# A change to a kernel

A Trainium2 kernel in Tile. Each change is traced through the code before it is run; then its result is given, and at the end why.

## The inputs

From the reference program:

~~~python
D_MODEL = 1024
BATCH = 1
SEQ = 1024
DEPTH = 2
CHUNK = 64
Q_BLOCK = 128
EPS = 1e-6
D_FF = 4 * D_MODEL
A_HEADS = 4
A_DQK = 128
A_DV = D_MODEL // A_HEADS
B_HEADS = 8
B_NOPE = 128
B_ROPE = 64
B_VDIM = D_MODEL // B_HEADS
B_QLORA = 384
B_KVLORA = 256
ROPE_THETA = 10000.0
N_A = DEPTH // 2
N_B = DEPTH - N_A
A_PROJ = A_HEADS * (2 * A_DQK + A_DV) + D_MODEL + 2 * A_HEADS
kernel_name = "yoco_mlstm_mla_hybrid"
~~~

The reference program's inputs, by name, type and shape:

~~~text
x: float32 [1, 1024, 1024]
c: float32 [1, 1024]
positions: int32 [1, 1024]
mod_w: float32 [2, 1024, 6144]
mod_b: float32 [2, 6144]
norm_g: float32 [2, 4, 1024]
ffn_w1: float32 [2, 1024, 4096]
ffn_w2: float32 [2, 4096, 1024]
a_w_in: float32 [1, 1024, 3080]
a_b_gates: float32 [1, 8]
a_head_norm: float32 [1, 4, 256]
a_w_out: float32 [1, 1024, 1024]
b_w_qa: float32 [1, 1024, 384]
b_q_norm: float32 [1, 384]
b_w_qb: float32 [1, 384, 1536]
b_w_o: float32 [1, 1024, 1024]
kv_mod_w: float32 [1024, 2048]
kv_mod_b: float32 [2048]
kv_norm: float32 [1024]
w_dkv: float32 [1024, 320]
kv_lora_norm: float32 [256]
w_ukv: float32 [256, 2048]
~~~

## The kernel

This version passes the check below. Parts that the changes do not touch are left out, as marked.

~~~python
from collections import deque
from contextlib import ExitStack
import numpy as np
import concourse.bass as bass
import concourse.tile as tile
from concourse import mybir
from concourse.masks import make_identity
F32 = mybir.dt.float32
F32R = mybir.dt.float32r
BF16 = mybir.dt.bfloat16
I32 = mybir.dt.int32
AF = mybir.ActivationFunctionType
ALU = mybir.AluOpType
AX = mybir.AxisListType
PSUM = bass.MemoryType.PSUM
DRAM = bass.MemoryType.DRAM
D = 1024
SEQ = 1024
P = 128
NT = SEQ // P
KD = D // P
DFF = 4096
NF = DFF // P
FG = 4
AH = 4
ADV = 256
BH = 8
NOPE = 128
ROPE = 64
QL = 384
KVL = 256
EPS = 1e-6
NEG = -1e30
UW = 1032
NU = 52
TC_ARGS = dict(schedule_with_timeline_sim=True)
RSQRT_MAGIC = float(0x5F3759DF - 2**22 - 2**31)
ROUND_MAGIC = 12582912.0
def _two_pi_pieces():
    rest, out = 2.0 * np.pi, []
    for bits in (9, 21, 33):
        c = np.floor(rest * 2.0**bits) / 2.0**bits if bits < 33 else float(np.float32(rest))
        out.append(float(c))
        rest -= c
    return out
def bcast(ap, n):
    return bass.AP(tensor=ap.tensor, offset=ap.offset, ap=[[0, P], [1, n]])
def finish(steps):
    while True:
        try:
            next(steps)
        except StopIteration as e:
            return e.value
class Trunk:
    def __init__(self, ctx, tc, out, T, stop=None, dbg=None):
        self.tc, self.nc, self.out, self.T = tc, tc.nc, out, T
        self.V, self.S, self.G, self.PE = tc.nc.vector, tc.nc.scalar, tc.nc.gpsimd, tc.nc.tensor
        self.dma = tc.nc.sync.dma_start
        e = ctx.enter_context
        self.cp = e(tc.tile_pool(name="const", bufs=1))
        self.up = e(tc.tile_pool(name="unit", bufs=NU))
        self.wp = e(tc.tile_pool(name="work", bufs=2))
        self.pp = e(tc.tile_pool(name="psum", bufs=1, space=PSUM))
        self.dp = e(tc.tile_pool(name="dram", bufs=1, space=DRAM))
        self.n = 0
        self.todo, self.loaded, self.ready = deque(), deque(), {}
        self.ahead, self.early = 2, 2
        self.stop, self.dbg = stop, dbg or {}
    def nm(self, s):
        self.n += 1
        return f"{s}_{self.n}"
    def U(self, s="u", dt=F32):
        return self.up.tile([P, UW], dt, tag="u", name=self.nm(s))
    def C(self, s, shape, dt=F32):
        return self.cp.tile(shape, dt, tag=s, name=s)
    def W(self, s, shape, dt=F32, bufs=None):
        return self.wp.tile(shape, dt, tag=s, name=self.nm(s), **({"bufs": bufs} if bufs else {}))
    def MM(self):
        return self.pp.tile([P, 1024], F32, tag="mm", name=self.nm("mm"), bufs=2)
    def SM(self):
        return self.pp.tile([P, 512], F32, tag="sm", name=self.nm("sm"), bufs=4)
    def split(self, hi, lo, src):
        self.S.copy(hi, src)
        self.V.tensor_tensor(out=lo, in0=src, in1=hi.bitcast(F32), op=ALU.subtract)
    def split_scaled(self, hi, lo, src):
        c = float(np.float32((NOPE + ROPE) ** -0.5))
        self.S.activation(hi, src, AF.Copy, scale=c)
        self.V.scalar_tensor_tensor(out=lo, in0=src, scalar=c, in1=hi.bitcast(F32), op0=ALU.mult, op1=ALU.subtract)
    def plan(self, key, parts, n, split=None):
        self.todo.append((key, parts, n, split))
    def _raw(self):
        key, parts, n, split = self.todo.popleft()
        raw = self.U("raw")
        for view, src in parts:
            self.dma(out=view(raw), in_=src)
        self.loaded.append((key, raw, n, split))
    def _split(self):
        if not self.loaded:
            self._raw()
        key, raw, n, split = self.loaded.popleft()
        hi, lo = self.U("whi", F32R), self.U("wlo", F32R)
        if split is None:
            self.split(hi[:, :n], lo[:, :n], raw[:, :n])
        else:
            split(hi, lo, raw)
        self.ready[key] = (hi, lo)
    def pump(self):
        while len(self.ready) < self.ahead and (self.todo or self.loaded):
            self._split()
        while len(self.loaded) < self.early and self.todo:
            self._raw()
    def take(self, key):
        while key not in self.ready:
            self._split()
        w = self.ready.pop(key)
        self.pump()
        return w
    def mm3(self, out, a, b, start, stop):
        mm = self.PE.matmul
        mm(out, a[0], b[0], start=start, stop=False)
        mm(out, a[0], b[1], start=False, stop=False)
        mm(out, a[1], b[0], start=False, stop=stop)
    def rsqrt(self, ssq, n, scale):
        V = self.V
        v, y, t = (self.W(f"rs{c}", [P, 4], bufs=8)[:, :n] for c in "vyt")
        V.tensor_scalar(out=v, in0=ssq, scalar1=0.5 * scale, scalar2=0.5 * EPS, op0=ALU.mult, op1=ALU.add)
        V.tensor_scalar(out=y.bitcast(I32), in0=v.bitcast(I32), scalar1=-0.5, scalar2=RSQRT_MAGIC, op0=ALU.mult, op1=ALU.add)
# ... lines 128 to 135 left out
    def rms(self, src, n, junk):
        ssq = self.W("ssq", [P, 1], bufs=8)
        self.S.activation(junk[:, :n], src, AF.Square, accum_out=ssq)
        return self.rsqrt(ssq, 1, 1.0 / n)
    def transposes(self, out, srcs):
        for j, s in enumerate(srcs):
            self.PE.transpose(out[: s.shape[-1], j * P : j * P + s.shape[0]], s, self.ident[: s.shape[0], : s.shape[0]])
    def consts(self):
        T, V, S, G, PE, dma = self.T, self.V, self.S, self.G, self.PE, self.dma
        rb = self.U("rows")
        rows = rb[:104, :P]
        dma(out=rows[96:104], in_=T["c"].rearrange("o (k p) -> (o k) p", p=P))
        dma(out=rows[0:64], in_=T["norm_g"].rearrange("l n (k p) -> (l n k) p", p=P))
        dma(out=rows[64:72], in_=T["kv_norm"].rearrange("(k p) -> k p", p=P))
        dma(out=rows[72:80], in_=T["a_head_norm"].rearrange("l h (k p) -> (l h k) p", p=P))
        dma(out=rows[80:96], in_=T["kv_mod_b"].rearrange("(k p) -> k p", p=P))
        brows = rb[:96, P : 2 * P]
        dma(out=brows, in_=T["mod_b"].rearrange("l (k p) -> (l k) p", p=P))
        self.ident = self.C("ident", [P, P])
        make_identity(self.nc, self.ident)
        self.ones = self.C("ones", [P, P])
        G.memset(self.ones, 1.0)
        cols = self.cols = self.C("cols", [P, 104])
        bcols = self.bcols = self.C("bcols", [P, 96])
        ps = self.SM()
        self.transposes(ps, [rows])
        V.tensor_copy(cols, ps[:, :104])
        ps = self.SM()
        self.transposes(ps, [brows])
        V.tensor_copy(bcols, ps[:, :96])
        self.cact = self.C("cact", [P, KD])
        S.activation(self.cact, cols[:, 96:104], AF.Sigmoid)
        V.tensor_tensor(out=self.cact, in0=self.cact, in1=cols[:, 96:104], op=ALU.mult)
        self.headg = cols[:, 72:80]
        self.mask = self.C("mask", [1, P + 64], BF16)
        G.memset(self.mask[:, :64], 1.0)
        G.memset(self.mask[:, 64:P], 0.0)
        G.memset(self.mask[:, P:], NEG)
        self.modcol = self.C("modcol", [P, 14, KD])
        self.modrows = self.dp.tile([14, KD, P], F32, name="modrows")
        self.kvg = self.C("kvg", [P, KVL])
        self.dma(out=self.kvg, in_=bcast(T["kv_lora_norm"], KVL))
        self.qg = self.C("qg", [P, QL])
        self.dma(out=self.qg, in_=bcast(T["b_q_norm"], QL))
    def normg(self, l, n):
        o = (l * 4 + n) * KD
        return self.cols[:, o : o + KD]
# ... lines 183 to 198 left out
        ps = self.SM()
# ... lines 200 to 202 left out
        self.V.tensor_tensor(out=col, in0=ps[:, :KD], in1=bcol, op=ALU.add)
# ... lines 204 to 207 left out
        ps = self.SM()
# ... lines 209 to 212 left out
    def layer_mod(self, l, j):
        kind = "bag"[j % 3]
        g = {1: 0, 2: 1, 4: 2, 5: 3}.get(j)
        o = (l * 6 + j) * KD
        return self.mod_row(
            l * 6 + j,
            self.T["mod_w"][l][:, j * D : (j + 1) * D],
            self.bcols[:, o : o + KD],
            kind,
            None if g is None else self.normg(l, g),
        )
    def kv_mod(self, j):
        return self.mod_row(
            12 + j,
            self.T["kv_mod_w"][:, j * D : (j + 1) * D],
            self.cols[:, 80 + j * KD : 88 + j * KD],
            "ba"[j],
            self.cols[:, 64:72],
        )
    def row(self, r):
        t = self.U("row")[:, :D]
        self.dma(out=t, in_=bcast(self.modrows[r], D))
        return t
    def modulated(self, x, a, b):
        h = self.U("h")[:, :D]
        r = self.rms(x, D, h)
        self.V.scalar_tensor_tensor(out=h, in0=x, scalar=r, in1=a, op0=ALU.mult, op1=ALU.mult)
        self.G.tensor_tensor(out=h, in0=h, in1=b, op=ALU.add)
        return h
    def hT_alloc(self):
        return [[None] * 4 for _ in range(2)]
    def hT_write(self, hT, tb, h):
        half, o = divmod(tb, 4)
        if hT[half][0] is None:
            hT[half] = [(self.U("hTh", F32R), self.U("hTl", F32R)) for _ in range(4)]
        for q in range(2):
            ps = self.SM()
            self.transposes(ps, [h[:, (4 * q + j) * P : (4 * q + j + 1) * P] for j in range(4)])
            for i in range(2):
                hi, lo = (
                    u[:, :1024].rearrange("p (k t) -> p k t", k=2)[:, :, o * P : (o + 1) * P] for u in hT[half][2 * q + i]
                )
                self.split(hi, lo, ps[:, i * 256 : (i + 1) * 256].rearrange("p (k t) -> p k t", k=2))
    @staticmethod
    def hT_half(hT, half, k):
        return tuple(u[:, (k % 2) * 512 : (k % 2) * 512 + 512] for u in hT[half][k // 2])
    @staticmethod
    def hT_tb(hT, tb, k):
        o = (k % 2) * 512 + (tb % 4) * P
        return tuple(u[:, o : o + P] for u in hT[tb // 4][k // 2])
    def tb_split(self, h):
        hi, lo = self.U("tbh", F32R), self.U("tbl", F32R)
        for q in range(2):
            ps = self.SM()
            self.transposes(ps, [h[:, (4 * q + j) * P : (4 * q + j + 1) * P] for j in range(4)])
            s = slice(q * 512, q * 512 + 512)
            self.split(hi[:, s], lo[:, s], ps)
        return hi, lo
    def proj_T(self, w, hT):
        ps = self.MM()
        for half in range(2):
            for k in range(KD):
                a = tuple(u[:, k * P : (k + 1) * P] for u in w)
                self.mm3(ps[:, half * 512 : half * 512 + 512], a, self.hT_half(hT, half, k), k == 0, k == KD - 1)
        return ps
    def plan_cols(self, key, src, c0):
        v = src[:, c0 : c0 + P].rearrange("(k p) c -> p k c", p=P)
        self.plan(key, [(lambda t: t[:, :D].rearrange("p (k c) -> p k c", k=KD), v)], D)
    def plan_rows(self, key, src, k):
        self.plan(key, [(lambda t: t[:, :D], src[k * P : (k + 1) * P, :])], D)
    def out_proj(self, aT, w):
        ps = self.MM()
        for dh in range(2):
            o = ps[:, dh * 512 : dh * 512 + 512]
            for k in range(KD):
                a = tuple(u[:, k * P : (k + 1) * P] for u in aT)
                self.mm3(o, a, tuple(u[:, dh * 512 : dh * 512 + 512] for u in w[k]), k == 0, k == KD - 1)
        return ps
    def residual(self, y, g, x):
        t = self.U("xn")[:, :D]
        r = self.rms(y, D, t)
        self.V.scalar_tensor_tensor(out=t, in0=y, scalar=r, in1=g, op0=ALU.mult, op1=ALU.mult)
        self.V.tensor_tensor(out=t, in0=t, in1=x, op=ALU.add)
        return t
    def load_x(self, src, tb):
        x = self.U("x")[:, :D]
        self.dma(out=x, in_=src[tb * P : (tb + 1) * P, :])
        return x
    def plan_mlp(self, l):
        w1, w2 = self.T["ffn_w1"][l], self.T["ffn_w2"][l]
        self.plan_cols(("up", l, 0), w1, 0)
        for fs in self.GROUPS:
            for f in fs:
                if f + 1 < NF:
                    self.plan_cols(("up", l, f + 1), w1, (f + 1) * P)
            for f in fs:
                self.plan_rows(("down", l, f), w2, f)
    GROUPS = [range(f, f + 2) for f in range(0, NF - 4, 2)] + [range(NF - 4, NF)]
    def mlp(self, l, hT, done, extra):
        y = [None] * NT
        us = {}
        def up(f):
            w = self.take(("up", l, f))
            ps = self.proj_T(w, hT)
            r = self.U("relu")[:, :D]
            self.S.activation(r, ps, AF.Relu)
            hi, lo = self.U("uh", F32R), self.U("ul", F32R)
            self.S.activation(hi[:, :D], r, AF.Square)
            self.V.tensor_tensor(out=r, in0=r, in1=r, op=ALU.mult)
            self.V.tensor_tensor(out=lo[:, :D], in0=r, in1=hi[:, :D].bitcast(F32), op=ALU.subtract)
            us[f] = (hi, lo)
        def down(fs):
            ws = {f: self.take(("down", l, f)) for f in fs}
            for tb in range(NT):
                ps = self.MM()
                for dh in range(2):
                    for f in fs:
                        a = tuple(u[:, tb * P : (tb + 1) * P] for u in us[f])
                        b = tuple(u[:, dh * 512 : dh * 512 + 512] for u in ws[f])
                        self.mm3(ps[:, dh * 512 : dh * 512 + 512], a, b, f == fs[0], f == fs[-1])
                if fs[0] == 0:
                    y[tb] = self.U("y")[:, :D]
                    self.S.copy(y[tb], ps)
                else:
                    self.V.tensor_tensor(out=y[tb], in0=y[tb], in1=ps, op=ALU.add)
                if fs[-1] == NF - 1:
                    done(tb, y[tb])
            for f in fs:
                del us[f]
        up(0)
        for fs in self.GROUPS:
            for f in fs:
                if f + 1 < NF:
                    up(f + 1)
                for _ in range(3):
                    next(extra, None)
            if fs[-1] == NF - 1:
                finish(extra)
                self.ahead, self.early = 0, 0
            down(fs)
    VP = 344
# ... lines 354 to 359 left out
                def view(lo, hi, n=n):
                    return lambda t: t[:, :n].rearrange("p (k c) -> p k c", c=self.VP)[:, :, lo:hi]
# ... lines 362 to 372 left out
    def layer_a(self):
        T, V, S, G, PE, dma = self.T, self.V, self.S, self.G, self.PE, self.dma
        x_in = T["x"].rearrange("o s d -> (o s) d")
        VP = self.VP
# ... lines 377 to 379 left out
        self.ahead, self.early = 0, 3
        self.pump()
        xs[1] = self.load_x(x_in, 1)
        hT = self.hT_alloc()
# ... lines 384 to 386 left out
        def proj_piece(w, tb):
            ps = self.SM()
            for k in range(KD):
                o = (k % 3) * VP
                b = tuple(u[:, o : o + VP] for u in w[k // 3])
                self.mm3(ps[:, :VP], self.hT_tb(hT, tb, k), b, k == 0, k == KD - 1)
            return ps
        def put_v(tb, v0, ps, c0, n):
            vv = vext[tb].rearrange("p (h e) -> p h e", h=AH)
            done = 0
            while done < n:
                h, e = divmod(v0 + done, ADV)
                m = min(n - done, ADV - e)
                S.copy(vv[:, h, e : e + m], ps[:, c0 + done : c0 + done + m])
                done += m
        def norm(tb):
            x = xs.pop(tb)
            if tb + 2 < NT:
                xs[tb + 2] = self.load_x(x_in, tb + 2)
            self.hT_write(hT, tb, self.modulated(x, arow, brow))
        def values(w, tb):
            ps = proj_piece(w, tb)
            V.tensor_copy(gi.rearrange("p (h c) -> p h c", c=NT)[:, :, tb], ps[:, 0:4])
            V.tensor_copy(gf.rearrange("p (h c) -> p h c", c=NT)[:, :, tb], ps[:, 4:8])
            vext[tb] = self.U("vext")
            vv = vext[tb].rearrange("p (h e) -> p h e", h=AH)
            G.memset(vv[:, :, 256:257], 1.0)
            G.memset(vv[:, :, 257:258], 0.0)
            put_v(tb, 0, ps, 8, VP - 8)
        self.ahead, self.early = 0, 0
        w = [self.take(("v", 0, g)) for g in range(3)]
        for tb in range(NT + 1):
# ... lines 419 to 432 left out
        self.ahead = 2
        def qk(c, scale):
            u = [None] * 4
            for h in range(AH):
                ps = self.proj_T(self.take((c, h)), hT)
                for j in range(4):
                    if h == 0:
                        u[j] = self.U("qk")
                    dst = u[j][:, : AH * 256].rearrange("p (h t) -> p h t", h=AH)[:, h]
                    S.activation(dst, ps[:, j * 256 : (j + 1) * 256], AF.Copy, scale=scale)
                for _ in range(2):
                    next(mods, None)
            return u
# ... lines 446 to 463 left out
        hT = self.hT_alloc()
        hn = {0: self.mlstm_chunk(0, q, k, vext, Cst)}
        w_out = [self.take(("wout", k)) for k in range(KD)]
        for tb in range(NT):
# ... lines 468 to 472 left out
    NORM_AFTER = {3: (0,), 4: (1, 2), 5: (3,), 6: (4, 5), 7: (6, 7)}
    def mixer_start(self, l, x_in, name):
        out = self.dp.tile([SEQ, D], F32, name=name)
        setattr(self, name, out)
        self.mix = (l, x_in, out, self.row(6 * l + 2), {0: self.load_x(x_in, 0)}, {}, {})
        self.ab2 = None
    def mixer_out(self, tb, y, hT):
        l, x_in, x_out, g1, xs, late, hs = self.mix
        self.mixer_flush(hT)
        if tb + 1 < NT:
            xs[tb + 1] = self.load_x(x_in, tb + 1)
        late[tb] = xn = self.residual(y, g1, xs.pop(tb))
        self.dma(out=x_out[tb * P : (tb + 1) * P, :], in_=xn)
        for t in self.NORM_AFTER.get(tb, ()):
            if t == 0:
                self.ab2 = self.row(6 * l + 4), self.row(6 * l + 3)
            hs[t] = self.modulated(late.pop(t), *self.ab2)
        if tb == NT - 1:
            self.mixer_flush(hT)
            del self.mix, self.ab2
    def mixer_flush(self, hT):
        hs = self.mix[-1]
        for t in list(hs):
            self.hT_write(hT, t, hs.pop(t))
    def first_mod(self):
        V, PE = self.V, self.PE
# ... lines 499 to 508 left out
        ps = self.MM()
# ... lines 510 to 525 left out
        ps = self.MM()
# ... lines 527 to 530 left out
    def gates(self, gi, gf):
        V, S, G, PE, dma = self.V, self.S, self.G, self.PE, self.dma
        pool = []
        def t(s, n=P, p=32):
            if not pool or pool[-1][1] + n > UW:
                pool.append([self.U("gate"), 0])
            u, o = pool[-1]
            pool[-1][1] += n
            return u[:p, o : o + n]
# ... lines 540 to 543 left out
        ps = self.SM()
        self.transposes(ps, [gi, gf])
        ig, f, e, s, z, p = t("ig"), t("f"), t("e"), t("s"), t("z"), t("p")
        V.tensor_scalar(out=ig, in0=ps[:32, 0:P], scalar1=bi, scalar2=None, op0=ALU.add)
        V.tensor_scalar(out=f, in0=ps[:32, P : 2 * P], scalar1=bf, scalar2=None, op0=ALU.add)
        S.activation(e, f, AF.Abs)
        S.activation(e, e, AF.Exp, scale=-1.0)
        V.tensor_scalar(out=s, in0=e, scalar1=2.0, scalar2=None, op0=ALU.add)
        V.reciprocal(out=s, in_=s)
        V.tensor_tensor(out=s, in0=s, in1=e, op=ALU.mult)
        V.tensor_tensor(out=z, in0=s, in1=s, op=ALU.mult)
        V.tensor_scalar(out=p, in0=z, scalar1=1.0 / 15, scalar2=None, op0=ALU.mult)
        for c in (13, 11, 9, 7, 5, 3):
            V.scalar_tensor_tensor(out=p, in0=p, scalar=1.0 / c, in1=z, op0=ALU.add, op1=ALU.mult)
        V.scalar_tensor_tensor(out=p, in0=p, scalar=1.0, in1=s, op0=ALU.add, op1=ALU.mult)
        V.tensor_scalar(out=f, in0=f, scalar1=0.0, scalar2=None, op0=ALU.min)
        V.scalar_tensor_tensor(out=f, in0=p, scalar=-2.0, in1=f, op0=ALU.mult, op1=ALU.add)
# ... lines 561 to 563 left out
        V.tensor_tensor(out=a, in0=ig, in1=b, op=ALU.subtract)
# ... lines 565 to 567 left out
        V.tensor_tensor(out=gm, in0=mx[:, P - 1 : P], in1=bl, op=ALU.add)
        ps = self.SM()
# ... lines 570 to 582 left out
        ps = self.SM()
# ... lines 584 to 589 left out
        V.tensor_scalar(out=nb, in0=mx, scalar1=mp, scalar2=-1.0, op0=ALU.max, op1=ALU.mult)
        S.activation(w, nb, AF.Exp, bias=mp)
        V.tensor_tensor(out=em, in0=nb, in1=b, op=ALU.subtract)
        S.activation(em, em, AF.Exp)
        db, dec = t("db", 1), t("dec", 1)
        V.tensor_tensor(out=db, in0=bl, in1=mc[:, 0:1], op=ALU.subtract)
        S.activation(wk, a, AF.Exp, bias=db)
        S.activation(dec, db, AF.Exp, bias=mp)
        self.grow = self.dp.tile([2, 32, P], F32, name="grow")
        dma(out=self.grow[0], in_=nb)
        dma(out=self.grow[1], in_=w)
        ps = self.SM()
# ... lines 602 to 604 left out
        V.tensor_scalar(out=diag, in0=self.ident[:32, :32], scalar1=dec, scalar2=None, op0=ALU.mult)
# ... lines 606 to 608 left out
    def load_nw(self, c):
        nw = self.U("nw")[:, :1024].rearrange("p (w h t) -> p w h t", w=2, h=AH)
        for j in range(2):
            src = self.grow
            ap = [[0, P], [NT * P, AH], [1, P]]
            self.dma(out=nw[:, j], in_=bass.AP(tensor=src.tensor, offset=src.offset + (j * 32 + c) * P, ap=ap))
        self.nw[c] = nw
    def mlstm_chunk(self, c, q, k, vext, Cst):
        V, S, G, PE = self.V, self.S, self.G, self.PE
# ... lines 618 to 627 left out
        G.affine_select(out=nw[:, 0], in_=nw[:, 0], pattern=[[0, AH], [1, P]], compare_op=ALU.is_ge, fill=NEG, base=0, channel_multiplier=-1)
# ... lines 629 to 632 left out
        ps = self.SM().rearrange("p (h t) -> p h t", h=AH)
        for h in range(AH):
            PE.matmul(ps[:, h], ks[:, h], qs[:, h], start=True, stop=True)
        V.tensor_tensor(out=pt, in0=pt, in1=ps, op=ALU.mult)
# ... lines 637 to 660 left out
        V.tensor_tensor(out=dd, in0=dd, in1=ge, op=ALU.max)
        V.reciprocal(out=r1, in_=dd)
# ... lines 663 to 666 left out
        V.tensor_tensor(out=r1, in0=r1, in1=r2, op=ALU.mult)
        V.tensor_tensor(out=hn, in0=num[:, :, :ADV], in1=r1.unsqueeze(2).to_broadcast([P, AH, ADV]), op=ALU.mult)
        return hn.rearrange("p h e -> p (h e)")
    def gate_split(self, tb, hn, sg):
        hi, lo, gt = self.U("aTh", F32R), self.U("aTl", F32R), self.U("gt")
        for qd in range(2):
            ps = self.SM()
            self.transposes(ps, [hn[:, (4 * qd + j) * P : (4 * qd + j + 1) * P] for j in range(4)])
            g = sg[qd][tb // 2][:, :1024].rearrange("p (j t) -> p j t", j=4)[:, :, (tb % 2) * P : (tb % 2) * P + P]
            s = slice(qd * 512, qd * 512 + 512)
            t = gt[:, s].rearrange("p (j t) -> p j t", j=4)
            self.V.tensor_tensor(out=t, in0=ps.rearrange("p (j t) -> p j t", j=4), in1=g, op=ALU.mult)
            self.split(hi[:, s], lo[:, s], gt[:, s])
        return hi, lo
    def rope_tables(self):
        T, V, S, G, PE = self.T, self.V, self.S, self.G, self.PE
# ... lines 683 to 686 left out
        ps = self.SM()
# ... lines 688 to 695 left out
        for tb in range(NT):
# ... lines 697 to 699 left out
        def rounded(dst, scale):
            V.tensor_scalar(out=dst, in0=r, scalar1=scale, scalar2=ROUND_MAGIC, op0=ALU.mult, op1=ALU.add)
            V.tensor_scalar(out=dst, in0=dst, scalar1=-ROUND_MAGIC, scalar2=None, op0=ALU.add)
        def take(n, c):
            V.scalar_tensor_tensor(
                out=r.rearrange("p a b -> p (a b)"), in0=n.rearrange("p a b -> p (a b)"), scalar=-c, in1=r.rearrange("p a b -> p (a b)"),
                op0=ALU.mult, op1=ALU.add,
            )
# ... lines 708 to 715 left out
        V.tensor_scalar(out=r, in0=r, scalar1=3.1415925, scalar2=-3.1415925, op0=ALU.min, op1=ALU.max)
        half = self.C("halfpi", [P, 1])
# ... lines 718 to 721 left out
    def rope(self, dst, src, tb, nh, tmp):
        V = self.V
        x = src.rearrange("p h (s i) -> p h s i", s=2)
        shape = [P, nh, 2, 32]
        c, s = (t[:, tb].unsqueeze(1).unsqueeze(1).to_broadcast(shape) for t in (self.cos, self.sin))
        a, b = (tmp[:, j * nh * 64 : (j + 1) * nh * 64].rearrange("p (h s i) -> p h s i", h=nh, s=2) for j in range(2))
        V.tensor_tensor(out=a, in0=x, in1=c, op=ALU.mult)
        V.tensor_tensor(out=b, in0=x, in1=s, op=ALU.mult)
        V.tensor_tensor(out=dst[:, :, 0, 0:32], in0=a[:, :, 0], in1=b[:, :, 1], op=ALU.subtract)
        V.tensor_tensor(out=dst[:, :, 0, 32:64], in0=b[:, :, 0], in1=a[:, :, 1], op=ALU.add)
        self.G.tensor_copy(dst[:, :, 1], dst[:, :, 0])
    def plan_latent(self):
        T, V, S, PE = self.T, self.V, self.S, self.PE
        m = self.modcol
        self.lb = {}
        def plan(name, src, n, kg, a, b, o):
            for k0 in range(0, KD, kg):
                nk = min(kg, KD - k0)
                def split(hi, lo, raw, k0=k0, nk=nk):
                    if not self.lb:
                        self.lb["bias"] = self.U("lbias")
                    if k0 == 0:
                        self.lb[name] = self.SM()
                    ps = self.lb[name]
                    sh = self.U("sh")
                    for i in range(nk):
                        k, s = k0 + i, slice(i * n, (i + 1) * n)
                        S.activation(hi[:, s], raw[:, s], AF.Copy, scale=a[:, k : k + 1])
                        V.scalar_tensor_tensor(
                            out=lo[:, s], in0=raw[:, s], scalar=a[:, k : k + 1], in1=hi[:, s].bitcast(F32), op0=ALU.mult, op1=ALU.subtract
                        )
                        r = sh[:, i * P : (i + 1) * P]
                        V.tensor_scalar(out=r, in0=self.ones, scalar1=b[:, k : k + 1], scalar2=None, op0=ALU.mult)
                        PE.matmul(ps[:, :n], r, raw[:, s], start=k == 0, stop=k == KD - 1)
                    if k0 + nk == KD:
                        S.copy(self.lb["bias"][:, o : o + n], ps[:, :n])
                v = src[k0 * P : (k0 + nk) * P, :].rearrange("(k p) c -> p k c", p=P)
                view = lambda t, nk=nk: t[:, : nk * n].rearrange("p (k c) -> p k c", k=nk)
                self.plan((name, k0 // kg), [(view, v)], nk * n, split)
        n = KVL + ROPE
        plan("dkv", T["w_dkv"], n, 3, m[:, 13], m[:, 12], 0)
        plan("qa", T["b_w_qa"][0], QL, 2, m[:, 7], m[:, 6], n)
    def latent_in(self, x):
        t = self.U("lat")
        return t, self.rms(x, D, t[:, :D]), self.tb_split(x)
    def latent_mix(self, t, r, h):
        n = KVL + ROPE
        u = self.U("lat")
        for dst, w, n, kg, o in ((t, self.wdkv, n, 3, 0), (u, self.wqa, QL, 2, n)):
            ps = self.SM()
            for k in range(KD):
                c = (k % kg) * n
                a = tuple(v[:, k * P : (k + 1) * P] for v in h)
                self.mm3(ps[:, :n], a, tuple(v[:, c : c + n] for v in w[k // kg]), k == 0, k == KD - 1)
            self.V.scalar_tensor_tensor(out=dst[:, :n], in0=ps[:, :n], scalar=r, in1=self.lb["bias"][:, o : o + n], op0=ALU.mult, op1=ALU.add)
        return t, u
    def latent_norm(self, tb, t, u):
        V = self.V
        n = KVL + ROPE
        rk = self.rms(t[:, :KVL], KVL, t[:, 512 : 512 + KVL])
        V.scalar_tensor_tensor(out=t[:, 512 : 512 + KVL], in0=t[:, :KVL], scalar=rk, in1=self.kvg, op0=ALU.mult, op1=ALU.mult)
        kr = t[:, 768 : 768 + P]
        self.rope(kr.rearrange("p (h d i) -> p h d i", h=1, d=2), t[:, KVL:n].rearrange("p (h i) -> p h i", h=1), tb, 1, u[:, 900:1028])
        rq = self.rms(u[:, :QL], QL, u[:, 512 : 512 + QL])
        V.scalar_tensor_tensor(out=u[:, 512 : 512 + QL], in0=u[:, :QL], scalar=rq, in1=self.qg, op0=ALU.mult, op1=ALU.mult)
        return t, u
    def latent_out(self, tb, t, u):
        V, S = self.V, self.S
        pt = self.SM()
        self.transposes(pt, [t[:, 512 + j * P : 512 + (j + 1) * P] for j in range(3)])
        half, o = divmod(tb, 4)
        if tb == 0:
            self.krh, self.krs = self.U("krh", F32R), self.U("krs", F32R)
            self.ckvT = [None, None]
        if o == 0:
            self.ckvT[half] = (self.U("ckvh", F32R), self.U("ckvl", F32R))
        hi, lo = (w[:, :1024].rearrange("p (k t) -> p k t", k=2)[:, :, o * P : (o + 1) * P] for w in self.ckvT[half])
        self.split(hi, lo, pt[:, :256].rearrange("p (k t) -> p k t", k=2))
        s = slice(tb * P, (tb + 1) * P)
        kp = pt[:, 256:384]
        S.copy(self.krh[:, s], kp)
        S.copy(self.krs[0:64, s], kp[0:64])
        V.tensor_tensor(out=self.krs[64:128, s], in0=kp[64:128], in1=self.krh[64:128, s].bitcast(F32), op=ALU.subtract)
        pt = self.SM()
        self.transposes(pt, [u[:, 512 + j * P : 512 + (j + 1) * P] for j in range(3)])
        if tb == 0:
            self.qaT = [(self.U("qah", F32R), self.U("qal", F32R)) for _ in range(3)]
        for k in range(3):
            self.split(self.qaT[k][0][:, s], self.qaT[k][1][:, s], pt[:, k * P : (k + 1) * P])
    def plan_b(self):
        T = self.T
        wq = T["b_w_qb"][0].rearrange("(k p) (h c) -> p k h c", p=P, h=BH)
        def rope_cols(g):
            parts = [
                (lambda t, k=k: t[:, k * 256 : (k + 1) * 256].rearrange("p (h c) -> p h c", h=4), wq[:, k, 4 * g : 4 * g + 4, NOPE:])
                for k in range(3)
            ]
            self.plan(("qr", g), parts, 768)
        rope_cols(0)
        wkv = T["w_ukv"].rearrange("(k p) (h c) -> p k h c", p=P, h=BH)
        def head_cols(h):
            parts = [(lambda t, k=k: t[:, k * P : (k + 1) * P], wkv[:, k, h, :NOPE]) for k in range(2)]
            parts += [(lambda t, k=k: t[:, 256 + k * P : 384 + k * P], wq[:, k, h, :NOPE]) for k in range(3)]
            self.plan(("qk", h), parts, 640)
        for hp in range(BH // 2):
# ... lines 827 to 830 left out
            ]
            self.plan(("val", hp), parts, 512)
            if hp == 2:
                rope_cols(1)
            head_cols(2 * hp + 1)
        for k in range(KD):
            self.plan_rows(("wo", k), T["b_w_o"][0], k)
    def q_rope(self, g, tp, w):
        S, V = self.S, self.V
        def project(tb):
            ps = self.SM()[:, :256]
            for k in range(3):
                a = tuple(u[:, tb * P : (tb + 1) * P] for u in self.qaT[k])
                self.mm3(ps, a, tuple(u[:, k * 256 : (k + 1) * 256] for u in w), k == 0, k == 2)
            qd = self.U("qd")[:, :1024]
            self.rope(qd[:, :512].rearrange("p (h d i) -> p h d i", h=4, d=2), ps.rearrange("p (h i) -> p h i", h=4), tb, 4, qd[:, 512:])
            return qd
        def transpose(tb, qd):
            if tb % 2 == 0:
                self.qrh[g][tp] = self.U("qrh", F32R)
            if self.qrl[g][tp // 2] is None:
                self.qrl[g][tp // 2] = self.U("qrl", F32R)
            pt = self.SM()
            self.transposes(pt, [qd[:, j * P : (j + 1) * P] for j in range(4)])
            o = (tb % 2) * P
            hi = self.qrh[g][tp][:, :1024].rearrange("p (h t) -> p h t", h=4)[:, :, o : o + P]
            lo = self.qrl[g][tp // 2][:, (tp % 2) * 512 : (tp % 2) * 512 + 512].rearrange("p (h t) -> p h t", h=2)[:, :, o : o + P]
            src = pt.rearrange("p (h t) -> p h t", h=4)
            c = float(np.float32((NOPE + ROPE) ** -0.5))
            S.activation(hi, src, AF.Copy, scale=c)
            for r in range(2):
                rows, hs = slice(64 * r, 64 * r + 64), slice(2 * r, 2 * r + 2)
                V.scalar_tensor_tensor(
                    out=lo[rows], in0=src[rows, hs], scalar=c, in1=hi[rows, hs].bitcast(F32), op0=ALU.mult, op1=ALU.subtract
                )
        tbs = (2 * tp, 2 * tp + 1)
        qd = [project(tb) for tb in tbs]
        for tb, q in zip(tbs, qd):
            transpose(tb, q)
    def values_pair(self, hp):
        v = [None] * 2
        wu = self.take(("val", hp))
        for tp in range(NT // 2):
            ps = self.SM()
            for i in range(2):
                half, o = divmod(2 * tp + i, 4)
                for k in range(2):
                    a = tuple(u[:, k * 512 + o * P : k * 512 + (o + 1) * P] for u in self.ckvT[half])
                    b = tuple(u[:, k * 256 : (k + 1) * 256] for u in wu)
                    self.mm3(ps[:, i * 256 : (i + 1) * 256], a, b, k == 0, k == 1)
            if tp % 2 == 0:
                v[tp // 2] = self.U("vh", F32R), self.U("vl", F32R)
            s = slice((tp % 2) * 512, (tp % 2) * 512 + 512)
            self.split(v[tp // 2][0][:, s], v[tp // 2][1][:, s], ps)
        return v
    def head_proj(self, h):
        hp, i = divmod(h, 2)
        w = self.take(("qk", h))
        ps = self.MM()
        for half in range(2):
            for k in range(2):
                a = tuple(u[:, k * P : (k + 1) * P] for u in w)
                b = tuple(u[:, k * 512 : k * 512 + 512] for u in self.ckvT[half])
                self.mm3(ps[:, half * 512 : half * 512 + 512], a, b, k == 0, k == 1)
        kT = (self.U("kh", F32R), self.U("kl", F32R))
        self.split(kT[0][:, :1024], kT[1][:, :1024], ps)
        ps = self.MM()
        for half in range(2):
            for k in range(3):
                a = tuple(u[:, 256 + k * P : 384 + k * P] for u in w)
                b = tuple(u[:, half * 512 : half * 512 + 512] for u in self.qaT[k])
                self.mm3(ps[:, half * 512 : half * 512 + 512], a, b, k == 0, k == 2)
        qT = (self.U("qh", F32R), self.U("ql", F32R))
        self.split_scaled(qT[0][:, :1024], qT[1][:, :1024], ps)
        if i == 0:
            self.v = self.values_pair(hp)
        return qT, kT, self.v
    def attention(self):
        self.qrh, self.qrl = [[None] * 4 for _ in range(2)], [[None] * 2 for _ in range(2)]
        wr = self.take(("qr", 0))
        for tp in range(NT // 2):
            self.q_rope(0, tp, wr)
        OT = [[None] * 4 for _ in range(2)]
        heads = {0: self.head_proj(0)}
        def scores(h, tp):
            qT, kT, _ = heads[h]
            tbs = (2 * tp, 2 * tp + 1)
            if tp < 2:
                u = self.U("p")
                ps_ = [u[:, : tbs[1] * P], u[:, tbs[1] * P : (2 * tbs[1] + 1) * P]]
            else:
                ps_ = [self.U("p")[:, : (tb + 1) * P] for tb in tbs]
            for tb, p in zip(tbs, ps_):
                self.softmax_block(h, tb, qT, kT, p)
            return ps_
        def flip(h, tp, ps_):
            pT = [None] * ((2 * tp + 5) // 4)
            for tb, p in zip((2 * tp, 2 * tp + 1), ps_):
                for qd in range((tb + 4) // 4):
                    nj = min(4, tb + 1 - 4 * qd)
                    pt = self.SM()
                    self.transposes(pt, [p[:, (4 * qd + j) * P : (4 * qd + j + 1) * P] for j in range(nj)])
                    if pT[qd] is None:
                        if tp == 0:
                            u = self.U("pT", F32R)
                            pT[qd] = u[:, :512], u[:, 512:1024]
                        else:
                            pT[qd] = self.U("pTh", F32R)[:, :1024], self.U("pTl", F32R)[:, :1024]
                    hi, lo = (u.rearrange("p (j t) -> p j t", t=256)[:, :nj, (tb % 2) * P : (tb % 2) * P + P] for u in pT[qd])
                    self.split(hi, lo, pt[:, : nj * P].rearrange("p (j t) -> p j t", t=P))
            return pT
        def mix(h, tp, pT):
            v = heads[h][2]
            g, i = h // 4, h % 2
            ps = self.SM()
            for j in range(2 * tp + 2):
                o = (j % 4) * 256 + i * P
                a = tuple(u[:, o : o + P] for u in v[j // 4])
                t0 = P if j == 2 * tp + 1 else 0
                b = tuple(u[:, (j % 4) * 256 + t0 : (j % 4 + 1) * 256] for u in pT[j // 4])
                self.mm3(ps[:, t0:256], a, b, j == 0, j == 2 * tp + 1)
            if OT[g][tp] is None:
                OT[g][tp] = self.U("OT")
            self.S.copy(OT[g][tp][:, (h % 4) * 256 : (h % 4 + 1) * 256], ps[:, :256])
        queue = deque()
        for h in range(BH):
            if h == 3:
                wr = self.take(("qr", 1))
            for n, tp in enumerate((3, 0, 2, 1)):
                old = queue.popleft() if len(queue) == 2 else None
                if old:
                    pT = flip(*old)
                queue.append((h, tp, scores(h, tp)))
                if n == 2 and h + 1 < BH:
                    heads[h + 1] = self.head_proj(h + 1)
                if old:
                    mix(*old[:2], pT)
                if h == 3:
                    self.q_rope(1, tp, wr)
        while queue:
            old = queue.popleft()
            mix(*old[:2], flip(*old))
        return OT
    def softmax_block(self, h, tb, qT, kT, p):
        V, S, PE = self.V, self.S, self.PE
        n = (tb + 1) * P
        np_ = 1 if n <= 512 else 2
        w = n // np_
        ps = self.SM()[:, :n].unsqueeze(1) if np_ == 1 else self.MM().rearrange("p (a b) -> p a b", a=2)[:, :, :w]
        ts = slice(tb * P, (tb + 1) * P)
        o = (h % 4) * 256 + (tb % 2) * P
        g, tp, r = h // 4, tb // 2, 64 * ((h % 4) // 2)
        qrh = self.qrh[g][tp][:, o : o + P]
        o = (tp % 2) * 512 + (h % 2) * 256 + (tb % 2) * P
        qrl = self.qrl[g][tp // 2][r : r + 64, o : o + P]
        for i in range(np_):
            s = slice(i * w, (i + 1) * w)
            out = ps[:, i]
            a, b = tuple(u[:, ts] for u in qT), tuple(u[:, s] for u in kT)
            self.mm3(out, a, b, True, False)
            PE.matmul(out, qrh, self.krs[:, s], start=False, stop=False)
            PE.matmul(out, qrl, self.krh[r : r + 64, s], start=False, stop=i < np_ - 1)
        PE.matmul(ps[:, np_ - 1, w - 64 : w], self.mask[:, :P], self.mask[:, P : P + 64], start=False, stop=True)
        m, sm = self.W("smax", [P, 1], bufs=4), self.W("ssum", [P, 1], bufs=4)
        V.tensor_reduce(out=m, in_=ps, op=ALU.max, axis=AX.XY, negate=True)
        S.activation(p.rearrange("p (a b) -> p a b", a=np_), ps, AF.Exp, bias=m, accum_out=sm)
        V.reciprocal(out=sm, in_=sm)
        V.tensor_scalar(out=p, in0=p, scalar1=sm, scalar2=None, op0=ALU.mult)
    def layer_b_out(self, OT):
        hT = self.hT_alloc()
        self.mixer_start(1, self.x2, "x3")
        w_o = [self.take(("wo", k)) for k in range(KD)]
        def split(tb):
            aT = (self.U("oTh", F32R), self.U("oTl", F32R))
            for g in range(2):
                src = OT[g][tb // 2][:, :1024].rearrange("p (h t) -> p h t", h=4)[:, :, (tb % 2) * P : (tb % 2) * P + P]
                hi, lo = (u[:, g * 512 : (g + 1) * 512].rearrange("p (h t) -> p h t", h=4) for u in aT)
                self.split(hi, lo, src)
            return aT
        aT = split(0)
        for tb in range(NT):
            nxt = split(tb + 1) if tb + 1 < NT else None
            self.mixer_out(tb, self.out_proj(aT, w_o), hT)
            aT = nxt
        return hT
    def run(self):
        self.consts()
        hT = self.layer_a()
        if self.stop == "a":
            return
        self.plan_mlp(0)
        self.plan_latent()
        self.plan_b()
        self.plan_mlp(1)
        extra = (
            s
            for mod in [lambda j=j: self.layer_mod(1, j) for j in (0, 1)]
            + [lambda j=j: self.kv_mod(j) for j in (0, 1)]
            + [lambda j=j: self.layer_mod(1, j) for j in (2, 3, 4, 5)]
            for s in mod()
        )
        self.x2 = self.dp.tile([SEQ, D], F32, name="x2")
        st = {"mix": {}, "lat": {}, "x": {}}
        def later(tb, xn=None):
            if tb - 1 in st["mix"]:
                st["lat"][tb - 1] = self.latent_mix(*st["mix"].pop(tb - 1))
            if tb - 2 in st["lat"]:
                self.latent_out(tb - 2, *st["lat"].pop(tb - 2))
            if xn is not None:
                st["mix"][tb] = self.latent_in(xn)
            if tb - 1 in st["lat"]:
                self.latent_norm(tb - 1, *st["lat"][tb - 1])
        def done0(tb, y):
            if tb == 0:
                self.ahead, self.early = 0, 0
                st["g"] = self.row(5)
                st["x"][0] = self.load_x(self.x1, 0)
                self.wdkv = [self.take(("dkv", j)) for j in range(3)]
                self.wqa = [self.take(("qa", j)) for j in range(4)]
            if tb + 1 < NT:
                st["x"][tb + 1] = self.load_x(self.x1, tb + 1)
            xn = self.residual(y, st["g"], st["x"].pop(tb))
            self.dma(out=self.x2[tb * P : (tb + 1) * P, :], in_=xn)
            later(tb, xn)
        self.mlp(0, hT, done0, extra)
        later(NT)
        later(NT + 1)
        if self.stop == "f0":
            return
        del hT, self.wdkv, self.wqa, self.lb
        st.clear()
        OT = self.attention()
        self.ahead, self.early = 2, 2
        hT = self.layer_b_out(OT)
        if self.stop == "b":
            return
        outf = self.out.rearrange("o s d -> (o s) d")
        fin = {}
        def done1(tb, y):
            if tb == 0:
                fin["g"] = self.row(11)
                fin[0] = self.load_x(self.x3, 0)
            if tb + 1 < NT:
                fin[tb + 1] = self.load_x(self.x3, tb + 1)
            xn = self.residual(y, fin["g"], fin.pop(tb))
            self.dma(out=outf[tb * P : (tb + 1) * P, :], in_=xn)
        self.mlp(1, hT, done1, iter(()))
_INS = [
# ... lines 1079 to 1081 left out
def inv_freq():
    e = np.arange(0, ROPE, 2).astype(np.float32) / np.float32(ROPE)
    return (np.float64(10000.0) ** (-e.astype(np.float64))).astype(np.float32)
def kernel(**inputs):
# ... lines 1086 to 1089 left out
    for name in _INS + ["inv_freq"]:
        a = inv_freq() if name == "inv_freq" else np.ascontiguousarray(inputs[name])
        arrays[f"in_{name}_dram"] = a
        args[name] = nc.dram_tensor(f"in_{name}_dram", a.shape, mybir.dt.from_np(a.dtype), kind="ExternalInput").ap()
    out = nc.dram_tensor("out_0_dram", (1, SEQ, D), F32, kind="ExternalOutput").ap()
# ... lines 1095 to 1099 left out
~~~

## The check

Each version is built for the chip and then run in the instruction-level simulator with its race detector on. The run must end, and the outputs must be finite and agree with the reference within bounds. A version can fail by a data race, a semaphore race, a deadlock, NaN or inf, wrong values, a read of memory that it has not written, or a refusal by the build. The simulator fills memory that was never written with NaN and refuses most reads of bytes that still belong to an earlier tile. Tile gives a tile its slot at its first write; tiles of one tag take their slots in the order in which the code first writes them, while other ready work may be reordered; a deadlock over slots is found when the kernel is built.

## Change 1, to the kernel above

~~~diff
--- before.py
+++ after.py
@@ -288,11 +288,11 @@
                 a = tuple(u[:, k * P : (k + 1) * P] for u in aT)
                 self.mm3(o, a, tuple(u[:, dh * 512 : dh * 512 + 512] for u in w[k]), k == 0, k == KD - 1)
         return ps
-    def residual(self, y, g, x):
+    def residual(self, y, g, x, add=None):
         t = self.U("xn")[:, :D]
         r = self.rms(y, D, t)
         self.V.scalar_tensor_tensor(out=t, in0=y, scalar=r, in1=g, op0=ALU.mult, op1=ALU.mult)
-        self.V.tensor_tensor(out=t, in0=t, in1=x, op=ALU.add)
+        (add or self.V).tensor_tensor(out=t, in0=t, in1=x, op=ALU.add)
         return t
     def load_x(self, src, tb):
         x = self.U("x")[:, :D]
@@ -307,7 +307,7 @@
                     self.plan_cols(("up", l, f + 1), w1, (f + 1) * P)
             for f in fs:
                 self.plan_rows(("down", l, f), w2, f)
-    GROUPS = [range(f, f + 2) for f in range(0, NF - 4, 2)] + [range(NF - 4, NF)]
+    GROUPS = [range(f, f + 2) for f in range(0, NF - 6, 2)] + [range(NF - 6, NF)]
     def mlp(self, l, hT, done, extra):
         y = [None] * NT
         us = {}
@@ -767,6 +767,7 @@
     def latent_mix(self, t, r, h):
         n = KVL + ROPE
         u = self.U("lat")
+        yield t, u
         for dst, w, n, kg, o in ((t, self.wdkv, n, 3, 0), (u, self.wqa, QL, 2, n)):
             ps = self.SM()
             for k in range(KD):
@@ -774,7 +775,7 @@
                 a = tuple(v[:, k * P : (k + 1) * P] for v in h)
                 self.mm3(ps[:, :n], a, tuple(v[:, c : c + n] for v in w[k // kg]), k == 0, k == KD - 1)
             self.V.scalar_tensor_tensor(out=dst[:, :n], in0=ps[:, :n], scalar=r, in1=self.lb["bias"][:, o : o + n], op0=ALU.mult, op1=ALU.add)
-        return t, u
+            yield
     def latent_norm(self, tb, t, u):
         V = self.V
         n = KVL + ROPE
@@ -865,24 +866,21 @@
                 )
         tbs = (2 * tp, 2 * tp + 1)
         qd = [project(tb) for tb in tbs]
+        yield
         for tb, q in zip(tbs, qd):
             transpose(tb, q)
-    def values_pair(self, hp):
-        v = [None] * 2
-        wu = self.take(("val", hp))
-        for tp in range(NT // 2):
+    def values_pair(self, w, half):
+        v = self.v[half] = self.U("vh", F32R), self.U("vl", F32R)
+        for i in range(2):
             ps = self.SM()
-            for i in range(2):
-                half, o = divmod(2 * tp + i, 4)
+            for j in range(2):
+                o = 2 * i + j
                 for k in range(2):
                     a = tuple(u[:, k * 512 + o * P : k * 512 + (o + 1) * P] for u in self.ckvT[half])
-                    b = tuple(u[:, k * 256 : (k + 1) * 256] for u in wu)
-                    self.mm3(ps[:, i * 256 : (i + 1) * 256], a, b, k == 0, k == 1)
-            if tp % 2 == 0:
-                v[tp // 2] = self.U("vh", F32R), self.U("vl", F32R)
-            s = slice((tp % 2) * 512, (tp % 2) * 512 + 512)
-            self.split(v[tp // 2][0][:, s], v[tp // 2][1][:, s], ps)
-        return v
+                    b = tuple(u[:, k * 256 : (k + 1) * 256] for u in w)
+                    self.mm3(ps[:, j * 256 : (j + 1) * 256], a, b, k == 0, k == 1)
+            s = slice(i * 512, i * 512 + 512)
+            self.split(v[0][:, s], v[1][:, s], ps)
     def head_proj(self, h):
         hp, i = divmod(h, 2)
         w = self.take(("qk", h))
@@ -894,6 +892,7 @@
                 self.mm3(ps[:, half * 512 : half * 512 + 512], a, b, k == 0, k == 1)
         kT = (self.U("kh", F32R), self.U("kl", F32R))
         self.split(kT[0][:, :1024], kT[1][:, :1024], ps)
+        yield
         ps = self.MM()
         for half in range(2):
             for k in range(3):
@@ -902,16 +901,32 @@
                 self.mm3(ps[:, half * 512 : half * 512 + 512], a, b, k == 0, k == 2)
         qT = (self.U("qh", F32R), self.U("ql", F32R))
         self.split_scaled(qT[0][:, :1024], qT[1][:, :1024], ps)
+        yield
         if i == 0:
-            self.v = self.values_pair(hp)
+            self.v = [None] * 2
+            w = self.take(("val", hp))
+            for half in range(2):
+                self.values_pair(w, half)
+                yield
         return qT, kT, self.v
-    def attention(self):
+    def attention(self, later):
+        self.ahead, self.early = 2, 1
+        self.pump()
         self.qrh, self.qrl = [[None] * 4 for _ in range(2)], [[None] * 2 for _ in range(2)]
         wr = self.take(("qr", 0))
-        for tp in range(NT // 2):
-            self.q_rope(0, tp, wr)
         OT = [[None] * 4 for _ in range(2)]
-        heads = {0: self.head_proj(0)}
+        steps = [self.q_rope(0, tp, wr) for tp in range(NT // 2)]
+        later(NT)
+        next(steps[0])
+        later(NT + 1)
+        finish(steps[0]), next(steps[1])
+        finish(steps[1]), next(steps[2])
+        later(NT + 2)
+        finish(steps[2])
+        head = self.head_proj(0)
+        next(head), next(steps[3]), next(head), next(head)
+        heads = {0: finish(head)}
+        finish(steps[3])
         def scores(h, tp):
             qT, kT, _ = heads[h]
             tbs = (2 * tp, 2 * tp + 1)
@@ -956,21 +971,30 @@
         for h in range(BH):
             if h == 3:
                 wr = self.take(("qr", 1))
-            for n, tp in enumerate((3, 0, 2, 1)):
+            for n, tp in enumerate((3, 0, 2, 1) if h < BH - 1 else (3, 0, 1, 2)):
+                if h == BH - 1:
+                    m = 4 * (h - BH + 1) + n; self.ahead, self.early = max(2, m + 3), 2
+                    self.pump()
                 old = queue.popleft() if len(queue) == 2 else None
                 if old:
                     pT = flip(*old)
                 queue.append((h, tp, scores(h, tp)))
                 if n == 2 and h + 1 < BH:
-                    heads[h + 1] = self.head_proj(h + 1)
+                    heads[h + 1] = finish(self.head_proj(h + 1))
                 if old:
                     mix(*old[:2], pT)
                 if h == 3:
-                    self.q_rope(1, tp, wr)
+                    finish(self.q_rope(1, tp, wr))
+        self.ahead = KD
+        self.pump()
+        self.ahead, self.early = 0, 0
+        out = self.layer_b_out(OT)
         while queue:
             old = queue.popleft()
-            mix(*old[:2], flip(*old))
-        return OT
+            pT = flip(*old)
+            next(out)
+            mix(*old[:2], pT)
+        return finish(out)
     def softmax_block(self, h, tb, qT, kT, p):
         V, S, PE = self.V, self.S, self.PE
         n = (tb + 1) * P
@@ -1000,6 +1024,7 @@
         hT = self.hT_alloc()
         self.mixer_start(1, self.x2, "x3")
         w_o = [self.take(("wo", k)) for k in range(KD)]
+        self.ahead, self.early = 2, 2
         def split(tb):
             aT = (self.U("oTh", F32R), self.U("oTl", F32R))
             for g in range(2):
@@ -1009,9 +1034,13 @@
             return aT
         aT = split(0)
         for tb in range(NT):
-            nxt = split(tb + 1) if tb + 1 < NT else None
-            self.mixer_out(tb, self.out_proj(aT, w_o), hT)
-            aT = nxt
+            nxt = split(tb + 1) if tb % 2 == 0 else None
+            y = self.out_proj(aT, w_o)
+            self.mixer_out(tb, y, hT)
+            if tb < 2:
+                yield
+            if tb + 1 < NT:
+                aT = nxt or split(tb + 1)
         return hT
     def run(self):
         self.consts()
@@ -1030,16 +1059,20 @@
             for s in mod()
         )
         self.x2 = self.dp.tile([SEQ, D], F32, name="x2")
-        st = {"mix": {}, "lat": {}, "x": {}}
+        st = {"xn": None, "mix": {}, "lat": {}, "x": {}}
         def later(tb, xn=None):
-            if tb - 1 in st["mix"]:
-                st["lat"][tb - 1] = self.latent_mix(*st["mix"].pop(tb - 1))
-            if tb - 2 in st["lat"]:
-                self.latent_out(tb - 2, *st["lat"].pop(tb - 2))
-            if xn is not None:
-                st["mix"][tb] = self.latent_in(xn)
-            if tb - 1 in st["lat"]:
-                self.latent_norm(tb - 1, *st["lat"][tb - 1])
+            steps = self.latent_mix(*st["mix"].pop(tb - 2)) if tb - 2 in st["mix"] else iter(())
+            st["lat"][tb - 2] = next(steps, None)
+            next(steps, None)
+            if st["xn"] is not None:
+                st["mix"][tb - 1] = self.latent_in(st["xn"])
+            st["xn"] = xn
+            next(steps, None)
+            last = st["lat"].pop(tb - 3, None)
+            if last:
+                self.latent_out(tb - 3, *last)
+            if st["lat"][tb - 2]:
+                self.latent_norm(tb - 2, *st["lat"][tb - 2])
         def done0(tb, y):
             if tb == 0:
                 self.ahead, self.early = 0, 0
@@ -1049,19 +1082,14 @@
                 self.wqa = [self.take(("qa", j)) for j in range(4)]
             if tb + 1 < NT:
                 st["x"][tb + 1] = self.load_x(self.x1, tb + 1)
-            xn = self.residual(y, st["g"], st["x"].pop(tb))
+            xn = self.residual(y, st["g"], st["x"].pop(tb), self.G)
             self.dma(out=self.x2[tb * P : (tb + 1) * P, :], in_=xn)
             later(tb, xn)
         self.mlp(0, hT, done0, extra)
-        later(NT)
-        later(NT + 1)
-        if self.stop == "f0":
-            return
-        del hT, self.wdkv, self.wqa, self.lb
+        del hT
+        hT = self.attention(later)
+        del self.wdkv, self.wqa, self.lb
         st.clear()
-        OT = self.attention()
-        self.ahead, self.early = 2, 2
-        hT = self.layer_b_out(OT)
         if self.stop == "b":
             return
         outf = self.out.rearrange("o s d -> (o s) d")
~~~

### Trace

1. Diff in order:
- `residual` gets `add`, which picks the engine of the last add.
- `GROUPS` ends with a group of six (26..31) instead of four; this touches tag `u`, `us` and `ws`.
- `latent_mix` becomes a generator with three yields.
- `q_rope` yields between projecting and transposing.
- `values_pair(w, half)` fills `self.v[half]`.
- `head_proj` becomes a generator.
- `attention(later)` drives the last latent steps, changes the tp order for head 7, raises `ahead`, and interleaves `layer_b_out`.
- `layer_b_out` yields twice and splits `aT` in a new order.
- `later` has one more stage; `done0` passes `self.G`; `run` is re-ordered.

2. `residual` with `self.G`: `t` is a `u` tile and `x` comes from `load_x`, so both are SBUF fp32. The PSUM `y` of `mixer_out` is read only by ScalarE and VectorE instructions. The PSUM page of the Trainium skill bars GpSimd from PSUM, and no PSUM operand reaches it here. Legal.

3. `GROUPS`: `range(0, 26, 2)` gives pairs 0..25, then 26..31. `plan_mlp` and `mlp` walk the same list. The last group plans up 27..31, then down 26..31, and takes them in that order. `mm3` starts at `f == fs[0]` and stops at `f == fs[-1]`, so one chain of 18 matmuls runs per half. No key is missing.

4. Do 52 `u` slots survive the last group? At `up(31)`: hT 16, us 10 plus 2 new, y 8, current weight 2, ready 4, raw 2, relu 1, which is 45 before whatever the unseen `mod_row` holds. In `down`, hT is dead after `up(31)`. In `done0(0)`: us 12, ws 12, y 8, row 1, x0 1, wdkv 6, wqa 8, lbias 1 = 49, with raw and sh 51.

5. Carry this on. After tb 0: us/ws 24, y 7, row 1, x1 1, weights 14, bias 1, xn0 1 = 49. At tb 1, x2 and xn1 reach 51, y1 and x1 leave 49, and `latent_in(xn0)` adds three to 52; xn0 dies, leaving 51. At tb 2, x3 makes 52, and the first write of xn2 wants a 53rd slot. Its own y2 and x2 cannot leave first. Is this a deadlock?

6. The next slot can come from us/ws, freed by the down matmuls of tb 3..7. Those need only the `mm` tag and the existing y[3..7]: `self.V.tensor_tensor(out=y[tb], in0=y[tb], in1=ps, op=ALU.add)` writes no new `u` tile. The code between tb 2 and tb 7 uses `sm` for the latent work, never `mm`. The down work is therefore ready and may be moved ahead of the blocked xn2, since tiles of one tag keep the order of their first writes while other ready work may be reordered. After tb 7's matmuls, 24 slots return. No cycle, but a stall that leans on reordering.

7. `later` by hand. later(1): `latent_in(xn0)` fills mix[0]. later(2): mix[0] popped; the first `next` returns (t, u) before any write; the second runs dkv; `latent_in(xn1)`; the third runs qa; then `latent_norm(0)`. later(3): mix 1, `latent_out(0)`, norm 1. later(7): mix 5, in x6, out 4. later(8): mix 6, in x7, out 5. later(9): mix 7, out 6, norm 7. later(10): out 7. In later(0), lat[-2] is None and is tested. `n` in the tuple of `latent_mix` is evaluated before the loop rebinds it. Each of t and u is written before `latent_norm` reads it.

8. Does `q_rope` read `qaT` columns too early? steps[0] (tb 0, 1) starts after later(8), which has written tb 0..5. steps[1] uses 2, 3; steps[2] uses 4, 5. later(10) comes before `head_proj(0)` and `next(steps[3])`, so columns 6 and 7 exist. `finish(steps[3])` precedes the first `scores`.

9. `head_proj(0)` is advanced three times: k, q, then `take(("val", 0))` with half 0. `finish` does half 1 and returns the tuple. `o = 2*i + j` with destination `i * 512` matches the old tp mapping. `self.v = [None] * 2` builds a new list, so an older head keeps its own. Later heads use `finish(self.head_proj(h + 1))`.

10. Weight order: dkv and qa are all taken in `done0(0)`, so the pump at the start of `attention` meets qr 0 first. `lb`, `wdkv` and `wqa` are deleted only after `attention` returns, while `later` uses them inside. Part of `plan_b` is left out; its keys are unchanged.

11. Head 7, order 3, 0, 1, 2. Pops: n=0 (6,2), n=1 (6,1), n=2 (7,3), n=3 (7,0). Left are (7,1) and (7,2). `ahead` goes 3, 4, 5, 6. Slots at n=3: wo 12, raw 2, krh/krs 2, qrh/qrl 6, head 8, OT 8, queued p 2, pT 1, new p 2 = 43. At n=0: wo 6, raw 2, 2, 6, 8, 8, p 3, pT 4, new p 2 = 41. Both fit.

12. Is `OT` read before it is mixed? The first `next(out)` takes eight wo pairs with `ahead` 0, which are ready from the `ahead = KD` pump, and splits tb 0 and 1. Both read OT[g][0], finished by `mix` at n=3. It then yields; `mix(7,1)` follows. The second `next` runs tb 1 from `nxt` and yields before any split. `mix(7,2)` follows, then `finish` runs split(2) and split(3) on OT[g][1], split(4) on OT[g][2], and later OT[g][3], mixed at n=2. `if tb < 2: yield` stands before `aT = nxt or split(tb + 1)`, which keeps the order safe.

13. Slots in `layer_b_out`: at tb 0 wo 16, raw 2, OT 8, v 4, p 2, pT 2, row 1, x 2, aT 4, xn 1 = 42. At tb 7: wo 16, raw 2, rows 3, hT 16, late 2, hs 2, x 1, aT 2, OT 2 = 46. Fits. For the next MLP, `take(("up", 1, 0))` splits the held raws.

14. PSUM: `sm` stays four banks, `mm` two tiles of two. Each tile is used and evacuated near its first write; `lb` banks finish inside the `done0` takes. The two chains of `latent_mix` and the transposes of `latent_in` sit in separate tiles, so no `first_mm` clears another's open bits.

15. Weighing: data order holds everywhere traced. The riskiest access is split(2) on OT[g][1], closed by the yield placed before the split. The riskiest resource point is xn2 at 53 slots, closed by down matmuls that need no new `u` slot. The forecast is a pass, with the remaining doubt on a slot deadlock.

Verdict before the run: it passes the check (chance of passing: 80 in 100).

### Result

The version passed the check.

## Why change 1 passed

A near version deadlocked:

~~~text
DeadlockException: Deadlock detected!
Tile xn_2216_13631 (needed by I-13633, InstActivation from kernel.py::138) is waiting for a slot of tag 'u' of pool 'unit' (bufs=52); all of that tag's slots are held by OT_1553_10305, OT_1876_11981, hTh_2205_13603, hTh_2207_13605, hTh_2209_13607, hTh_2211_13609, hTl_2206_13604, hTl_2208_13606, hTl_2210_13608, hTl_2212_13610, raw_2153_13218, raw_2156_13224, row_2131_13174, row_2195_13528, row_2196_13530, whi_2035_12766, whi_2038_12772, whi_2059_12865, whi_2061_12869, whi_2077_12933, whi_2079_12937, whi_2100_13040, whi_2102_13044, whi_2133_13178, whi_2136_13184, whi_2139_13190, whi_2142_13196,  [cut]
[cut]
~~~

From that version to this one (the hunks that bear on the fault; 3 others are left out):

~~~diff
--- before.py
+++ after.py
@@ -972,7 +972,7 @@
             if h == 3:
                 wr = self.take(("qr", 1))
-            for n, tp in enumerate((3, 0, 2, 1)):
+            for n, tp in enumerate((3, 0, 2, 1) if h < BH - 1 else (3, 0, 1, 2)):
                 if h == BH - 1:
-                    self.ahead, self.early = 2 * n + 2, 2
+                    m = 4 * (h - BH + 1) + n; self.ahead, self.early = max(2, m + 3), 2
                     self.pump()
                 old = queue.popleft() if len(queue) == 2 else None
@@ -986,8 +986,14 @@
                 if h == 3:
                     finish(self.q_rope(1, tp, wr))
+        self.ahead = KD
+        self.pump()
+        self.ahead, self.early = 0, 0
+        out = self.layer_b_out(OT)
         while queue:
             old = queue.popleft()
-            mix(*old[:2], flip(*old))
-        return OT
+            pT = flip(*old)
+            next(out)
+            mix(*old[:2], pT)
+        return finish(out)
     def softmax_block(self, h, tb, qT, kT, p):
         V, S, PE = self.V, self.S, self.PE
@@ -1019,4 +1025,5 @@
         self.mixer_start(1, self.x2, "x3")
         w_o = [self.take(("wo", k)) for k in range(KD)]
+        self.ahead, self.early = 2, 2
         def split(tb):
             aT = (self.U("oTh", F32R), self.U("oTl", F32R))
~~~

The easiest break was the `u` pool while `layer_b_out` runs. The near version raised `self.ahead, self.early = 2 * n + 2, 2` during the last head, ending at 8, and did not lower it before the takes in `layer_b_out`. Its `run` hunk is not printed, but the names bear this out: after `row_2131` and one x tile, the 24 numbers from `whi_2133` to `raw_2156` are eight pumps of a hi, a lo and a raw. Each of the eight `take(("wo", k))` calls then pumped another pair, so eight `w_o` pairs and eight pairs planned for the next MLP were held: 32 slots, plus 2 raws.

The message fits. Rows 3, hT 8 and OT 2 bring these groups to 47 of 52, leaving 5 for kept `xn` tiles and x tiles. The waiting `xn_2216_13631` is in `residual` at tb 4, since the first half of hT is allocated by that trip's flush. The prefetched pairs are read only in `self.mlp(1, ...)`, after all this. The held list is cut, so the last few holders are not pinned.

The passing version pumps to `self.ahead = KD`, then sets `self.ahead, self.early = 0, 0` before `out = self.layer_b_out(OT)`. The takes add no pair. `self.ahead, self.early = 2, 2` comes after them, and no later take in that function calls the pump. That leaves 16 more slots. The rule comes from the message and the code: a first write needs a free slot of its tag. The build refused the near version, so no program existed.

On a chip. No chip run of this version is shown, and a pass in the simulator leaves that open.

The trace in hindsight. The forecast was right. Steps 11 to 13 decided it: step 12 notes the takes run "with `ahead` 0", and step 13 counts 16 `w_o` slots and 2 raws with no further pairs. It did not say that a leftover `ahead` of 8 would add 16, nor count tb 4, where the near version stuck.

Step 13 is false in "OT 2 = 46": `nxt = split(tb + 1)` at tb 6 makes the last split, so at tb 7 no OT is needed and its sum is 44. Steps 12 and 15 also give a wrong reason: the yield's place before `aT = nxt or split(tb + 1)` is not what guards OT[g][1]. With the yield after that line, `split(2)` would still run in the second `next(out)`, after `mix(7,1)`; having `mix(7,1)` between the two `next(out)` calls is what guards it.

Steps 5 and 6 rest on a guess about reordering around the 53rd slot; the result settles that this build found no deadlock there. Step 10 leans on left-out `plan_b` lines.

To carry over. When a change raises a prefetch depth in one phase, check where it is lowered before the next phase's takes, and count the pairs those takes pump in against that phase's peak trip.
